# A change to a kernel

A Trainium2 kernel in raw Bass. Each change is traced through the code before it is run; then its result is given, and at the end why.

## The inputs

From the reference program:

~~~python
D_MODEL = 1024
BATCH = 1
SEQ = 256
DEPTH = 2
CTX_LEN = 256
GRID_W = 64
RET_HEADS = 4
RET_DK = 128
RET_DV = 128
RET_W = RET_HEADS * RET_DV
RET_CHUNK = 128
NA_HEADS = 8
NA_DH = 64
NA_W = NA_HEADS * NA_DH
NA_WIN_ROWS = 8
NA_WIN_COLS = 16
NA_ROW_BLOCK = 8
GQA_HEADS = 8
GQA_KV_HEADS = 2
GQA_DH = 64
GQA_W = GQA_HEADS * GQA_DH
GQA_KV_W = GQA_KV_HEADS * GQA_DH
Q_BLOCK = 128
ROPE_THETA = 10000.0
EPS = 1e-6
N_BRANCH = 3
IN_SPLITS = (RET_W, RET_W, RET_W, RET_W, NA_W, NA_W, NA_W, NA_W, GQA_W, GQA_KV_W, GQA_KV_W, GQA_W, N_BRANCH * D_MODEL)
IN_COLS = 4 * RET_W + 4 * NA_W + 2 * GQA_W + 2 * GQA_KV_W + N_BRANCH * D_MODEL
N_MIXERS = 2
N_A = (DEPTH + 1) // 2
N_B = DEPTH // 2
D_FF = 2816
LRU_WIDTH = D_MODEL
LRU_HEADS = 16
LRU_HEAD_DIM = LRU_WIDTH // LRU_HEADS
LRU_C = 8.0
CONV_WIDTH = 4
SG_WIDTH = D_MODEL
SG_HEADS = 8
SG_HEAD_DIM = SG_WIDTH // SG_HEADS
CHUNK = 128
NORM_EPS = 1e-6
_drawn_inputs = setup_inputs
def setup_inputs(seed=0):
    out = dict(first_inputs(seed))
    for name, value in second_inputs(seed + 1).items():
        if name != "x":
            out[name + "_2"] = value
    return out
def setup_inputs(seed=0):
    import zlib
    import numpy as np
    out = dict(_drawn_inputs(seed))
    spreads = {}
    factors = {'norm_w': 2.894,
     'ret_gn_w': 5.487,
     'na_rpb': 8.0,
     'q_norm_w': 8.0,
     'k_norm_w': 8.0,
     'rec_gate_a_b_2': 60.81,
     'rec_gate_x_b_2': 32.919,
     'sg_v_norm_2': 3.601}
    for name, (base, spread) in spreads.items():
        noise = np.random.default_rng([zlib.crc32(name.encode()), seed]).standard_normal(out[name].shape)
        drawn = base * np.exp(spread * noise) if base else spread * noise
        out[name] = jnp.asarray(drawn.astype(out[name].dtype))
    for name, factor in factors.items():
        out[name] = (out[name] * factor).astype(out[name].dtype)
    return out
~~~

## The kernel

This version passes the check below. Parts that the changes do not touch are left out, as marked.

~~~python
from contextlib import ExitStack
import numpy as np
import concourse.bass as bass
from concourse import mybir
F32 = mybir.dt.float32
F32R = mybir.dt.float32r
ALU = mybir.AluOpType
ACT = mybir.ActivationFunctionType
AX_X = mybir.AxisListType.X
P = 128
D = 1024
KC = D // P
SEQ = 256
BOTH = 2 * SEQ
DEPTH = 2
GRID_W = 64
NA_HEADS = 8
DH = 64
D_FF = 2816
FC = D_FF // P
EPS = 1e-6
RAW = 6
# ... lines 23 to 37 stand in the diff
        ada = [("ada", *section, k) for section in ADA_BESIDE for k in range(KC)] if layer == 0 else []
        slots = list(ADA_SLOTS) if layer == 0 else [0] * len(ADA_SLOTS)
        def beside(tile):
            count = slots.pop(0)
            found = [tile] + ada[:count]
            del ada[:count]
            return found
        for c in range(4):
            for n, name in enumerate(("nk", "nv", "nq", "ng")):
                out.append((name, layer, c))
# ... lines 48 to 50 left out
        for q in range(4):
            out += beside(("mg", layer, KC + 2 * q)) + beside(("mg", layer, KC + 2 * q + 1))
            out.append(("w_na_o", layer, q))
        out += beside(("gk", layer, 0)) + beside(("gv", layer, 0))
        for c in range(4):
            out += [("gq", layer, c), ("gg", layer, c)]
            for q in {0: [], 1: [0], 2: [1], 3: [2, 3]}[c]:
# ... lines 58 to 64 stand in the diff
            for i in range(FC - 1):
                ffn += [("ffn_g", layer, f, i + 1), ("ffn_u", layer, f, i + 1), ("ffn_o", layer, f, i)]
            out += ffn + [("ffn_o", layer, f, FC - 1)]
            if f == 0 and layer == 0:
# ... lines 69 to 74 left out
TILES = tile_order()
NT = len(TILES)
SPLIT_TILES = [t for t, tile in enumerate(TILES) if tile[0] != "ada"]
SPLIT_NO = {t: n for n, t in enumerate(SPLIT_TILES)}
NS = len(SPLIT_TILES)
# ... lines 80 to 83 left out
def lay_out_weights(a):
    out = np.empty((NT, P, D), np.float32)
    gqa_rows = np.concatenate(GQA_COLS)
    for t, (kind, layer, *which) in enumerate(TILES):
        n = which[0]
        cols = slice(P * n, P * n + P)
        if kind == "ada":
            out[t] = a["ada_w"][layer][P * which[1]:P * which[1] + P, D * n:D * n + D]
        elif kind in ("gq", "gg"):
            out[t] = column_tile(a["w_in"][layer], IN_AT[kind] + GQA_COLS[n])
        elif kind in IN_AT:
# ... lines 95 to 97 left out
        elif kind in ("w_na_o", "w_ret_o"):
# ... lines 99 to 101 left out
        elif kind in ("ffn_g", "ffn_u"):
# ... lines 103 to 166 left out
def lay_out_bias(rpb):
    pad = np.pad(rpb, ((0, 0), (0, 0), (0, 0), (GRID_W - 16, GRID_W - 16)))
    shifted = np.stack([pad[..., GRID_W - 1 - q:2 * GRID_W - 1 - q] for q in range(GRID_W)], axis=3)
# ... lines 170 to 172 left out
class Step:
    def __init__(self, kind, n, rows=None, m_spread=None, spread=None, chunks=None, first=None, last=None,
# ... lines 175 to 179 left out
                 t_use=None, t_uses=None, tile=None, turn=None, u=None, up=None, what=None):
        self.kind, self.n = kind, n
        self.rows, self.m_spread, self.spread = rows, m_spread, spread
        self.chunks, self.first, self.last, self.units, self.how = chunks, first, last, units, how
        self.add_n, self.at, self.b, self.base = add_n, at, b, base
        self.before, self.bias, self.blocks, self.bn_at = before, bias, blocks, bn_at
        self.br, self.branch, self.c, self.cols = br, branch, c, cols
        self.dc, self.evac, self.f, self.first_half = dc, evac, f, first_half
        self.g, self.gate, self.h, self.half_n = g, gate, h, half_n
        self.hp, self.j, self.job, self.k = hp, j, job, k
        self.key_at, self.keys, self.layer, self.live = key_at, keys, layer, live
        self.m, self.m_n, self.mixer, self.norm = m, m_n, mixer, norm
        self.o_use, self.outs, self.part, self.s_use = o_use, outs, part, s_use
        self.slot, self.src, self.t = slot, src, t
        self.t_use, self.t_uses, self.tile, self.turn = t_use, t_uses, tile, turn
        self.u, self.up, self.what = u, up, what
class Schedule:
    def __init__(self):
# ... lines 198 to 201 left out
        self.split_n = AHEAD
# ... lines 203 to 208 left out
    def count(self, kind):
        n = self.counts.get(kind, 0)
        self.counts[kind] = n + 1
        return n
# ... lines 213 to 216 left out
    def add(self, kind, **fields):
        step = Step(kind=kind, n=self.count(kind), **fields)
        self.steps.append(step)
        return step
    def add_after_split(self, kind, **fields):
        step = Step(kind=kind, n=self.count(kind), **fields)
        self.lagged.append(step)
        return step
    def flush(self):
        self.steps += self.lagged
# ... lines 227 to 234 stand in the diff
            if self.background:
                self.background.pop(0)()
    def drain(self):
        if self.background:
            self.flush()
        while self.background:
            self.fill()
    def later(self, parts, add_step):
        self.due.append([parts, add_step])
    def turn_due(self):
        while self.due:
            self.due.pop(0)[1]()
    def part_done(self):
        for entry in self.due:
            entry[0] -= 1
        while self.due and self.due[0][0] <= 0:
            self.due.pop(0)[1]()
    def product(self, what, src, n, blocks=KC, parts=(3, 3, 2), **fields):
        kind = TILES[self.tile][0]
        assert kind == what, (kind, what, self.tile)
        first_half = blocks < KC and self.half == 0
        job = Step(kind="job", n=self.use("G"), tile=self.tile, src=src, cols=n, blocks=blocks, what=what,
                   first_half=first_half, half_n=self.count("half") if first_half else None, **fields)
# ... lines 258 to 260 left out
        self.flush()
        at = 0
# ... lines 263 to 272 left out
def schedule_layer(s, layer, h_norm):
# ... lines 274 to 334 left out
        after = dict(zip(units, units[1:] + [None]))
# ... lines 336 to 364 left out
        g.bias = s.add("bias", g=g)
# ... lines 366 to 371 left out
    ada = [(section, k) for section in ADA_BESIDE for k in range(KC)] if layer == 0 else []
    slots = list(ADA_SLOTS) if ada else [0] * len(ADA_SLOTS)
    def ada_tiles():
        count = slots.pop(0)
# ... lines 376 to 394 left out
        for dc in (2 * q, 2 * q + 1):
# ... lines 396 to 401 left out
        for i, dc in enumerate((2 * q, 2 * q + 1)):
# ... lines 403 to 413 left out
    def norm_job(name, g, what, n):
# ... lines 415 to 423 left out
        def rotate(st):
            rot = s.add("rotate", norm=st, g=g, what=what, m=s.use("M"))
# ... lines 426 to 448 left out
    s.drain()
    norm = new_norm(s, live if layer == 0 else SEQ)
    for dc in range(KC):
# ... lines 452 to 457 stand in the diff
def ada_tile(s, section, k):
# ... lines 459 to 464 stand in the diff
    if k == KC - 1:
        done = s.section
        done.tile = s.tile - 1
        s.add("ada_rows", u=done)
        def turn():
            done.m = s.use("M")
            s.add("ada_turn", u=done)
        s.later(2, turn)
def new_norm(s, cols, how=None, weight=None):
    return Step("norm", s.count("norm"), cols=cols, how=how, layer=weight, units=[], chunks=[])
def rms(s, norm):
    s.flush()
    norm_mean(s, norm)
    norm_spread(s, norm)
def norm_mean(s, norm):
    norm.m, norm.rows = s.use("M"), s.count("rows")
    s.add("norm_mean", norm=norm)
def norm_spread(s, norm):
    norm.m_spread = s.use("M")
    s.add("norm_spread", norm=norm)
def square(s, norm, k, chunks, up, after_split=False):
    add = s.add_after_split if after_split else s.add
    last = k + chunks == KC
    i = len(norm.units)
    st = add("square", norm=norm, k=k, blocks=chunks, up=up, first=i == 0, last=last, slot=i % 2,
             before=norm.units[i - 2] if i >= 3 else None,
             add_n=s.count("sq_add") if i and not last else None)
    norm.units.append(st)
def follow(s, norm, q, ups, after_split=False):
    if norm.how == "h":
        for k in (2 * q, 2 * q + 1):
            add = s.add_after_split if after_split else s.add
            norm.chunks.append(add("split_x", norm=norm, k=k, up=ups[k], h=s.count("h")))
    square(s, norm, 2 * q, 2, ups[2 * q + 1], after_split)
def normed(s, norm, k):
    split = norm.how == "ada"
# ... lines 501 to 509 stand in the diff
    s.add("prescale", norm=norm, k=k)
def build_schedule():
    s = Schedule()
    norm = new_norm(s, BOTH)
    for k in range(KC):
# ... lines 515 to 529 stand in the diff
    for layer in range(DEPTH):
        norm.how, norm.layer = "ada", layer
        if layer:
            s.add("ada_scale", layer=layer)
            rms(s, norm)
        for k in range(KC):
# ... lines 536 to 543 stand in the diff
    rms(s, norm)
    before, norm = norm, new_norm(s, SEQ, "h", ("ffn1_norm", 0))
    for q in range(KC // 2):
        ups = [normed(s, before, k) for k in (2 * q, 2 * q + 1)]
        follow(s, norm, q, [None] * (2 * q) + ups)
    for layer in range(DEPTH):
        norm = schedule_ffn(s, norm, "h", ("mix_norm", layer))
        mixer = schedule_recurrent if layer == 0 else schedule_spatial
        norm = mixer(s, norm, ("ffn2_norm", layer))
        norm = schedule_ffn(s, norm, *((("h", ("ffn1_norm", 1))) if layer == 0 else ("out", ("final_norm", 0))))
# ... lines 554 to 559 left out
def schedule_ffn(s, norm, how, weight):
    norm.m, norm.rows = s.use("M"), s.count("rows")
    norm.m_spread = s.use("M")
    ffn = s.add("ffn", t=s.tile, norm=norm, job=s.uses["G"], s_use=s.uses["S"])
    s.tile += 3 * FC
    s.split_n += 3 * FC
    after = new_norm(s, SEQ, how, weight)
# ... lines 567 to 634 left out
    norm = new_norm(s, SEQ, "h", weight)
# ... lines 636 to 646 left out
def block_kernel(nc, weights, params, consts, tokens, rpb, gate_a, gate_x, spatial, spatial_b, out):
# ... lines 648 to 650 left out
    with ctx:
        def sb(name, shape, dt=F32, stack=None):
            return (stack or ctx).enter_context(nc.sbuf_tensor(name, shape, dt))
        def sem(name):
            return ctx.enter_context(nc.semaphore(name))
# ... lines 656 to 661 left out
        h_hi = sb("h_hi", [P, KC, BOTH], F32R)
        h_lo = sb("h_lo", [P, KC, BOTH], F32R)
        par = sb("par", [P, NPARAM])
        con = sb("con", [P, NCONST])
        c_silu = sb("c_silu", [P, KC, 32])
        ada = sb("ada", [P, DEPTH, 24, 2])
        ada_a = sb("ada_a", [P, KC, 2])
# ... lines 669 to 676 left out
        rstd = sb("rstd", [P, BOTH])
        scaled = sb("scaled", [P, 2, BOTH])
# ... lines 679 to 690 left out
        bias = hb("bias", [P, 2, 2, 6 * GRID_W])
# ... lines 692 to 716 left out
        ada_rows = [merge_tanh[:, 0, :], bias[:, :, :, :].rearrange("p a b c -> p (a b c)")[:, 0:BOTH]]
# ... lines 718 to 752 left out
        bank = [ctx.enter_context(nc.psum_tensor(f"bank{i}", [P, 512], F32)) for i in range(8)]
        G, S, T, O, M = bank[0:2], bank[2:4], bank[4:6], bank[6], bank[7]
        raw_landed = [sem(f"raw_landed{i}") for i in range(RAW)]
# ... lines 756 to 768 left out
        m_free = sem("m_free")
        par_landed = sem("par_landed")
        con_landed = sem("con_landed")
        tok_landed = [sem(f"tok_landed{i}") for i in range(4)]
# ... lines 773 to 780 stand in the diff
        squared = sem("squared")
        sq_added = sem("sq_added")
        rstd_rows = sem("rstd_rows")
        f_ready = sem("f_ready")
        h_hi_ready = sem("h_hi_ready")
        h_lo_ready = sem("h_lo_ready")
        renormed = sem("renormed")
        a_ready = sem("a_ready")
# ... lines 789 to 847 left out
        def residual_ready(up, k):
            if up.kind == "tokens":
                return tok_landed[up.n], 16
            if up.kind in ("gated_residual", "plain_residual"):
                return evacuated(up.job)
            if up.kind == "normed":
                return renormed, k + 1
            if up.kind == "sg_gelu":
                return v_rows, up.c + 1
# ... lines 857 to 864 stand in the diff
        def rstd_of(norm):
            return scaled[:, 1, 0:SEQ] if norm.how == "v" else rstd[:, 0:norm.cols]
        def g_buf(g, which):
            if which == "q":
# ... lines 869 to 880 left out
        def gated_out(st):
            return (m_free, st.m + 1) if st.g.branch == "ret" else (o_free, st.g.o_use + 1)
        def key_blocks(u):
            return range(u.key_at // P, u.key_at // P + u.keys // P)
        Q_SCALE = {"na": DH ** -0.5, "ret": 1.0}
        K_SCALE = {"na": 1.0, "ret": float(np.float32(P) ** np.float32(-0.5))}
        DECAY = 3 * P
        ffn_bank = [M, T[0], T[1], O]
# ... lines 889 to 893 left out
        def _(sp):
# ... lines 895 to 899 left out
            with sp.Fori(0, full - 1) as r:
                for i in range(RAW):
                    sp.wait_ge(tile_used, r * RAW + (i + 1))
                    sp.dma_start(raw[:, i, :], weights[r * RAW + (RAW + i), :, :]).then_inc(raw_landed[i], 16)
            for t in range(full * RAW, NT):
                sp.wait_ge(tile_used, t - RAW + 1)
                sp.dma_start(raw[:, t % RAW, :], weights[t, :, :]).then_inc(raw_landed[t % RAW], 16)
# ... lines 907 to 912 left out
        def _(pool):
# ... lines 914 to 917 left out
            def bias_step(st):
# ... lines 919 to 922 left out
                pool.dma_start(bias[:, slot, :, :], rpb[g.layer, g.c]).then_inc(bias_landed[slot], 16)
                pool.wait_ge(con_landed, 16)
# ... lines 925 to 944 left out
            def rotate_step(st):
                pool.wait_ge(m_free, st.norm.spread.m + 1)
                pool.tensor_tensor(head_rows[:, st.n % 2, 0:SEQ], head_out[:, st.n % 2, 0:SEQ], C_("cos"), ALU.mult)\
                    .then_inc(cos_ready, 1)
            def merge_step(st):
# ... lines 950 to 953 left out
                pool.tensor_tensor(v, v, branch_sum[:, st.dc % 2, 0:st.cols], ALU.add).then_inc(added, 1)
            def row_rstd_of(m, n):
                pool.wait_ge(m_free, m + 1)
# ... lines 957 to 971 left out
            def ffn_step(st):
# ... lines 973 to 975 left out
                pool.wait_ge(m_free, st.norm.m_spread + 1)
                def scale_silu(i, r=None):
# ... lines 978 to 980 left out
                    pool.tensor_tensor(v, v, rstd[:, 0:SEQ], ALU.mult).then_inc(silu_scaled, 1)
# ... lines 982 to 990 left out
            def mixer_parameters(st):
                if st.n % 2:
                    return
                pool.wait_ge(h_lo_ready, st.norm.chunks[KC - 1].h + 1)
# ... lines 995 to 1024 left out
            for st in steps:
                if st.kind == "scores" and st.u.bias:
# ... lines 1027 to 1030 left out
        def _(act):
# ... lines 1032 to 1034 left out
            act.dma_start(con[:, :], consts).then_inc(con_landed, 16)
# ... lines 1036 to 1042 left out
            nc.scalar.activation(lam[:, 1, :], lam[:, 0, :], ACT.Exp, scale=-1.0).then_inc(set_up_act, 1)
            act.wait_ge(set_up_act, 5)
            act.wait_ge(set_up_dve, 1)
            nc.scalar.activation(lam[:, 0, :], lam[:, 1, :], ACT.Ln, bias=lam[:, 2, 0:1]).then_inc(set_up_act, 1)
            last = {"gate": None, "decay": None}
            def split_step(st):
                split(st.t, None)
            def ada_rows_step(st):
                u = st.u
                if u.n:
                    act.wait_ge(m_full, last["section"].m + 1)
                last["section"] = u
                act.wait_ge(tile_used, u.tile + 1)
                nc.scalar.activation(ada_rows[u.n >= len(ADA_FIRST)], T[u.t_use % 2][:, :], ACT.Copy)\
                    .then_inc(t_free[u.t_use % 2], 1)
            def split(t, r):
                if r is None and t >= NT:
                    return
                base, landed = (0, 0) if r is None else (r * (3 * ROUND), r * (16 * 3 * ROUND // RAW))
                act.wait_ge(raw_landed[t % RAW], landed + 16 * (t // RAW + 1))
                n = SPLIT_NO[t]
                if n >= SPLIT:
                    act.wait_ge(tile_used, base + (SPLIT_TILES[n - SPLIT] + 1))
                nc.scalar.activation(w_hi[:, n % SPLIT, :], raw[:, t % RAW, :], ACT.Copy).then_inc(hi_ready, 1)
            def square_step(st):
# ... lines 1068 to 1071 left out
                src = sg_v[:, st.k:st.k + n, :] if st.norm.how == "v" else x[:, st.k:st.k + n, 0:c]
                nc.scalar.activation(square_of(st).rearrange("p (a b) -> p a b", a=n), src, ACT.Square)\
                    .then_inc(squared, 1)
            def split_x_step(st):
                act.wait_ge(*residual_ready(st.up, st.k))
                nc.scalar.activation(h_hi[:, st.k, 0:SEQ], x[:, st.k, 0:SEQ], ACT.Copy, scale=norm_weight(st.norm, st.k))\
                    .then_inc(h_hi_ready, 1)
            def normed_step(st):
                norm, k = st.norm, st.k
                if norm.how == "out":
                    act.wait_ge(t_full, st.t_use + 1)
                    nc.scalar.activation(rows_out[:, :, P * k:P * k + P],
                                         T[st.t_use % 2][:, 0:SEQ].rearrange("p (t d) -> p t d", t=2), ACT.Copy)\
                        .then_inc(t_free[st.t_use % 2], 1)
                if norm.how != "ada":
                    return
                act.wait_ge(prescaled, KC * norm.layer + k + 1)
                act.wait_ge(a_ready, 2 * norm.layer + 2)
# ... lines 1090 to 1102 stand in the diff
                act.wait_ge(*complete(st.job))
                dst = g_buf(g, "q" if st.what == "query" else "k")
                scale = (Q_SCALE if st.what == "query" else K_SCALE)[g.branch]
                nc.scalar.activation(dst[:, 0, 0:n], G[st.job.n % 2][:, 0:n], ACT.Copy, scale=scale)\
                    .then_inc(qk_hi, 1)
            def rotate_step(st):
                dst, n = g_buf(st.g, "k" if st.what == "key" else "q"), st.norm.cols
                act.wait_ge(rot_sum, st.n + 1)
                nc.scalar.activation(dst[:, 0, 0:n], head_out[:, st.n % 2, 0:n], ACT.Copy).then_inc(rot_hi, 1)
            def value_rows_step(st):
                act.wait_ge(*complete(st.job))
                nc.scalar.activation(stage[:, :], G[st.job.n % 2][:, :], ACT.Copy).then_inc(g_free[st.job.n % 2], 1)
            def gate_step(st):
# ... lines 1116 to 1119 left out
                nc.scalar.activation(half_tanh[:, 0:st.cols], G[st.job.n % 2][:, 0:st.cols], ACT.Tanh, scale=0.5)\
                    .then_inc(th_ready, 1)
            def merge_gate_step(st):
# ... lines 1123 to 1125 left out
                nc.scalar.activation(merge_tanh[:, st.slot, 0:st.cols], G[st.job.n % 2][:, 0:st.cols], ACT.Tanh,
                                     scale=0.5).then_inc(g_free[st.job.n % 2], 1)
# ... lines 1128 to 1133 left out
            def scores_step(st):
                u = st.u
                for hp in range(2):
                    act.wait_ge(max_ready, 2 * u.n + hp + 1)
                    use, i = u.s_use + hp, stat(u, hp)
                    nc.scalar.activation(probs[:, hp, 0:u.keys], S[use % 2][:, 0:u.keys], ACT.Exp,
                                         bias=row_stat[:, 0, i:i + 1], accum_out=row_stat[:, 1, i:i + 1])\
# ... lines 1141 to 1153 left out
            def decay_step(st):
# ... lines 1155 to 1158 left out
                if st.n == 0:
                    act.wait_ge(con_landed, 16)
# ... lines 1161 to 1166 left out
                nc.scalar.activation(decay_s[:, 0, :], abs_dif[:, :], ACT.Exp, scale=lg(0, f)).then_inc(decay_exp, 1)
                nc.scalar.activation(decay_s[:, 1, :], abs_dif[:, :], ACT.Exp, scale=lg(0, b)).then_inc(decay_exp, 1)
# ... lines 1169 to 1181 left out
            def ffn_step(st):
# ... lines 1183 to 1187 left out
                def hid(i, r=None):
                    cnt = 0 if r is None else r * ROUND
                    act.wait_ge(hid_ready, cnt + (FC * f + i + 1))
                    nc.scalar.activation(hid_hi[:, i % 2, :], hidden[:, i % 2, :], ACT.Copy).then_inc(hid_hi_ready, 1)
# ... lines 1192 to 1218 left out
            def rec_decay_step(st):
                act.wait_ge(gates_ready, st.c + 1)
                act.wait_ge(set_up_dve, 9)
                scale = lam[:, 0, st.c:st.c + 1]
                nc.scalar.activation(th[:, st.c, :], g_a[:, st.c, :], ACT.Tanh, scale=scale).then_inc(decays, 1)
                act.wait_ge(decays, 2 * st.c + 1)
                nc.scalar.activation(g_a[:, st.c, :], g_a[:, st.c, :], ACT.Exp, scale=scale).then_inc(decays, 1)
            def rec_root_step(st):
                act.wait_ge(root_in, st.n + 1)
                nc.scalar.activation(th[:, st.c, :], th[:, st.c, :], ACT.Sqrt, scale=-1.0).then_inc(root_out, 1)
# ... lines 1229 to 1232 left out
            def mix_split(c, n):
                act.wait_ge(mix_ready, n + 1)
                nc.scalar.activation(mix_hi[:, c, :], mix_t[:, n % 2, :], ACT.Copy).then_inc(mix_hi_ready, 1)
# ... lines 1236 to 1243 left out
            def sg_turn_step(st):
                act.wait_ge(t_full, st.t_use + 1)
                nc.scalar.activation(sg_vt[:, st.c % 2, :], T[st.t_use % 2][:, 0:SEQ], ACT.Copy)\
                    .then_inc(t_free[st.t_use % 2], 1)
# ... lines 1248 to 1261 left out
        def _(dve):
# ... lines 1263 to 1276 left out
            def split(t, r=None):
# ... lines 1278 to 1281 left out
                dve.tensor_tensor(w_lo[:, t % RAW, :], raw[:, t % RAW, :], w_hi[:, SPLIT_NO[t] % SPLIT, :].bitcast(F32),
                                  ALU.subtract).then_inc(lo_ready, 1)
            def square_step(st):
                if st.first or st.last or not adds_on_dve(st):
                    return
                dve.wait_ge(squared, st.n + 1)
                n = st.blocks * st.norm.cols
                if st.add_n:
# ... lines 1290 to 1298 stand in the diff
                dve.wait_ge(m_full, u.m + 1)
                dve.wait_ge(par_landed, 16)
                b = par[:, at:at + KC].rearrange("p (h c) -> p h c", h=2).unsqueeze(3).to_broadcast([P, 2, 4, 2])
                dst = ada[:, u.layer, KC * u.c:KC * u.c + KC, :].rearrange("p (h c) j -> p h c j", h=2)
                sums = M[:, :].rearrange("p (c q h z) -> p q h c z", c=4, q=2, h=2)
                dve.tensor_tensor(dst, sums[:, 0, :, :, 0:2], b, ALU.add).then_inc(ada_part, 1)
                dve.wait_ge(ada_part, u.n + 1)
                dve.tensor_tensor(dst, sums[:, 1, :, :, 0:2], dst, ALU.add).then_inc(m_free, 1)
# ... lines 1307 to 1309 left out
            def ada_scale_step(st):
                at = PARAM_AT["norm_w"] + KC * st.layer
                dve.wait_ge(m_free, ada_m[st.layer])
                for j in range(2):
                    dve.scalar_tensor_tensor(out=ada_a[:, :, j], in0=ada[:, st.layer, KC:2 * KC, j], scalar=1.0,
                                             in1=par[:, at:at + KC], op0=ALU.add, op1=ALU.mult).then_inc(a_ready, 1)
# ... lines 1316 to 1318 left out
            def norm_spread_step(st):
                norm = st.norm
                dve.wait_ge(m_full, norm.m_spread + 1)
                dve.tensor_copy(rstd_of(norm), M[:, 0:norm.cols]).then_inc(m_free, 1)
            def mean_rows_of(m, rows, n):
# ... lines 1324 to 1326 left out
                dve.tensor_scalar(row_mean[:, 0:n], M[:, 0:n], EPS, None, ALU.add).then_inc(m_free, 1)
            def split_x_step(st):
# ... lines 1329 to 1331 left out
                dve.scalar_tensor_tensor(out=h_lo[:, k, 0:SEQ], in0=x[:, k, 0:SEQ], scalar=norm_weight(st.norm, k),
                                         in1=h_hi[:, k, 0:SEQ].bitcast(F32), op0=ALU.mult, op1=ALU.subtract)\
                    .then_inc(h_lo_ready, 1)
            def scaled_product(st, dst, norm=None):
                if norm is not None:
                    dve.wait_ge(m_free, norm.m_spread + 1)
                dve.wait_ge(*complete(st.job))
                dve.tensor_tensor(dst, G[st.job.n % 2][:, 0:SEQ], rstd[:, 0:SEQ], ALU.mult)\
# ... lines 1340 to 1346 left out
            def normed_step(st):
                norm, k, c = st.norm, st.k, st.norm.cols
                if norm.how == "ada":
                    ada_normed(st)
                    return
                if k == 0:
                    dve.wait_ge(m_free, norm.m_spread + 1)
                if norm.how == "out":
                    if k >= 2:
                        dve.wait_ge(t_full, st.t_use - 1)
                    dve.scalar_tensor_tensor(out=scaled[:, k % 2, 0:c], in0=x[:, k, 0:c], scalar=norm_weight(norm, k),
                                             in1=rstd[:, 0:c], op0=ALU.mult, op1=ALU.mult).then_inc(f_ready, 1)
                    return
                elif norm.how == "residual":
                    dve.scalar_tensor_tensor(out=x[:, k, 0:SEQ], in0=x[:, k, 0:SEQ], scalar=norm_weight(norm, k),
                                             in1=rstd[:, 0:SEQ], op0=ALU.mult, op1=ALU.mult).then_inc(renormed, 1)
                    return
                else:
                    dve.scalar_tensor_tensor(out=sg_v[:, k, :], in0=sg_v[:, k, :], scalar=norm_weight(norm, k),
# ... lines 1366 to 1384 stand in the diff
            def gate_step(st):
                th_count[0] += 1
                dve.wait_ge(th_ready, th_count[0])
# ... lines 1388 to 1394 left out
            def merge_step(st):
# ... lines 1396 to 1400 left out
                dst = m[:, st.dc, 0:c] if st.br == 0 else branch_sum[:, st.dc % 2, 0:c]
                dve.scalar_tensor_tensor(out=dst, in0=merge_tanh[:, st.dc % 2, 0:c], scalar=1.0,
                                         in1=G[st.job.n % 2][:, 0:c], op0=ALU.add, op1=ALU.mult)\
                    .then_inc(g_free[st.job.n % 2], 1)
                if st.br == 2:
                    dve.wait_ge(m_hi_ready, st.m_n + 1)
                    dve.scalar_tensor_tensor(out=m_lo[:, st.dc, 0:c], in0=m[:, st.dc, 0:c], scalar=0.5,
                                             in1=m_hi[:, st.dc, 0:c].bitcast(F32), op0=ALU.mult,
                                             op1=ALU.subtract).then_inc(m_lo_ready, 1)
# ... lines 1410 to 1423 left out
            def evacuate_step(st):
# ... lines 1425 to 1427 left out
                scale = (Q_SCALE if st.what == "query" else K_SCALE)[g.branch]
# ... lines 1429 to 1431 left out
            def scores_step(st):
                u = st.u
                banks = [S[(u.s_use + hp) % 2] for hp in range(2)]
                if u.bias:
                    dve.wait_ge(bias_ready, u.g.bias.n + 1)
# ... lines 1437 to 1460 left out
            def turn_out_step(st):
# ... lines 1462 to 1470 left out
                scale = gn_half[:, 4 * g.layer + g.c:4 * g.layer + g.c + 1] if g.branch == "ret" else 0.5
# ... lines 1472 to 1477 left out
                dve.tensor_tensor(o_lo[o][:, g.c, 0:g.live], gated[:, 0:g.live],
                                  o_hi[o][:, g.c, 0:g.live].bitcast(F32), ALU.subtract).then_inc(o_lo_ready, 1)
# ... lines 1480 to 1506 left out
            def head_spread_step(st):
# ... lines 1508 to 1512 left out
                dve.scalar_tensor_tensor(out=head_out[:, norm.n % 2, 0:n], in0=head_rows[:, norm.n % 2, 0:n], scalar=w,
                                         in1=M[:, 0:n], op0=ALU.mult, op1=ALU.mult).then_inc(m_free, 1)
            def rotate_step(st):
# ... lines 1516 to 1518 left out
                dve.tensor_tensor(head_sq[:, 0:SEQ], M[:, 0:SEQ], C_("sin"), ALU.mult).then_inc(m_free, 1)
                dve.wait_ge(cos_ready, st.n + 1)
                dve.wait_ge(m_free, st.m + 1)
# ... lines 1522 to 1527 left out
            def ffn_step(st):
# ... lines 1529 to 1544 left out
                def low(i, r=None):
                    cnt = 0 if r is None else r * ROUND
                    dve.wait_ge(hid_hi_ready, cnt + (FC * f + i + 1))
                    dve.tensor_tensor(hid_lo[:, i % 2, :], hidden[:, i % 2, :], hid_hi[:, i % 2, :].bitcast(F32),
                                      ALU.subtract).then_inc(hid_lo_ready, 1)
# ... lines 1550 to 1561 left out
                dve.wait_ge(m_free, st.norm.m_spread + 1)
# ... lines 1563 to 1659 left out
        def _(pe):
# ... lines 1661 to 1667 left out
            def product_step(st):
# ... lines 1669 to 1677 left out
                for i in range(st.at, st.at + st.part):
                    if job.src == "h":
                        if job.norm:
                            pe.wait_ge(h_lo_ready, job.norm.chunks[i].h + 1)
# ... lines 1682 to 1687 left out
                    elif job.src == "mix":
# ... lines 1689 to 1698 left out
            def ada_tile_step(st):
                u, k = st.u, st.k
                if k == 0:
                    pe.wait_ge(set_up_act, 2)
                    if u.t_use >= 2:
                        pe.wait_ge(t_free[u.t_use % 2], u.t_use // 2)
                pe.wait_ge(raw_landed[st.tile % RAW], 16 * (st.tile // RAW + 1))
                for j in range(2):
                    strip = 32 * (2 * (k % 2) + j)
                    ins = nc.tensor.matmul(T[u.t_use % 2][strip:strip + 32, :], c_silu[:, k, :],
                                           raw[:, st.tile % RAW, 512 * j:512 * j + 512], start=(k < 2),
                                           stop=(k >= KC - 2), skip_group_check=True)
                    if j == 0 and k == KC - 1:
                        ins.then_inc(t_full, 1)
                ins.then_inc(tile_used, 1)
            def ada_turn_step(st):
                u = st.u
                if u.n == 0:
                    pe.wait_ge(con_landed, 16)
                pe.wait_ge(*t_out(u.t_use))
                pe.wait_ge(m_free, u.m)
                for c in range(4):
                    ins = nc.tensor.transpose(M[:, P * c:P * c + P], ada_rows[u.n >= len(ADA_FIRST)][:, P * c:P * c + P],
                                              ident)
                ins.then_inc(m_full, 1)
            m_waited, mix_waited = [0], [0]
            def m_base(job):
                return 0 if job.tile < TILES.index(("w_out", 1, 0)) else KC
            def norm_mean_step(st):
                norm_mean(st.norm)
            def norm_spread_step(st):
                norm_spread(st.norm)
            def norm_mean(norm):
                c, halves = norm.cols, norm.units[0].blocks
                pe.wait_ge(sq_added, norm.units[-2].add_n + 1)
                pe.wait_ge(squared, norm.units[-1].n + 1)
                squares = [v[:, c * j:c * j + c] for v in (sum_sq, square_of(norm.units[-1])) for j in range(halves)]
                if norm.m:
                    pe.wait_ge(m_free, norm.m)
                for b in range(c // P):
                    for v in squares:
                        ins = nc.tensor.matmul(M[:, b:b + 1], v[:, P * b:P * b + P], C_("ones"),
                                               start=v is squares[0], stop=v is squares[-1])
                ins.then_inc(m_full, 1)
            def norm_spread(norm):
                pe.wait_ge(rstd_rows, norm.rows + 1)
                pe.wait_ge(m_free, norm.m_spread)
                for b in range(norm.cols // P):
                    ins = nc.tensor.matmul(M[:, P * b:P * b + P], row_rstd[:, b:b + 1].to_broadcast([P, P]), ident,
                                           start=True, stop=True)
                ins.then_inc(m_full, 1)
            def normed_step(st):
                if st.norm.how != "out":
                    return
                pe.wait_ge(f_ready, st.f + 1)
                pe.wait_ge(t_free[st.t_use % 2], st.t_use // 2)
                for b in range(2):
                    ins = nc.tensor.transpose(T[st.t_use % 2][:, P * b:P * b + P],
                                              scaled[:, st.k % 2, P * b:P * b + P], ident)
                ins.then_inc(t_full, 1)
            def value_turn_step(st):
                pe.wait_ge(*evacuated(st.evac.job))
                pe.wait_ge(m_free, st.m)
# ... lines 1762 to 1793 left out
            def values_step(st):
                u = st.u
                g = u.g.kv if u.g.branch == "gqa" else u.g
                for hp in range(2):
                    pe.wait_ge(*t_out(u.t_use + hp))
                if u.first and u.g.o_use:
                    pe.wait_ge(o_free, u.g.o_use)
                pe.wait_ge(m_free, g.v_turn.m + 1)
# ... lines 1802 to 1810 left out
            def turn_out_step(st):
# ... lines 1812 to 1815 left out
                pe.wait_ge(m_free, st.m)
# ... lines 1817 to 1830 left out
            def ret_out_step(st):
                g = st.g
                pe.wait_ge(*s_out(g.last_scores.s_use))
                pe.wait_ge(m_free, g.v_turn.m + 1)
# ... lines 1835 to 1843 left out
            def head_norm_step(st):
                pe.wait_ge(*evacuated(st.job))
                pe.wait_ge(m_free, st.m)
# ... lines 1847 to 1850 left out
            def head_spread_step(st):
                pe.wait_ge(rstd_rows, st.norm.rows + 1)
                pe.wait_ge(m_free, st.m)
# ... lines 1854 to 1858 left out
            def rotate_step(st):
                pe.wait_ge(m_free, st.norm.spread.m + 1)
                pe.wait_ge(m_free, st.m)
                nc.tensor.matmul(M[:, 0:SEQ], C_("swap"), head_out[:, st.n % 2, 0:SEQ], start=True, stop=True)\
                    .then_inc(m_full, 1)
            def ffn_step(st):
                f, t0, norm = st.n, st.t, st.norm
                def up(i, which, r=None, first=False):
# ... lines 1867 to 1875 left out
                    for k in range(KC):
                        if first:
                            pe.wait_ge(h_lo_ready, norm.chunks[k].h + 1)
# ... lines 1879 to 1923 left out
            def sg_turn_step(st):
                pe.wait_ge(v_normed, st.c + 1)
                pe.wait_ge(t_free[st.t_use % 2], st.t_use // 2)
# ... lines 1927 to 1930 left out
            def sg_mix_step(st):
                pe.wait_ge(*t_out(st.turn.t_use))
# ... lines 1933 to 1946 left out
def kernel(**inputs):
# ... lines 1948 to 1963 left out
    args = [nc.dram_tensor(f"in_{n}", v.shape, F32, kind="ExternalInput").ap() for n, v in arrays.items()]
    args.append(nc.dram_tensor("out", (SEQ, D), F32, kind="ExternalOutput").ap())
# ... lines 1966 to 1968 left out
~~~

## The check

Each version is built for the chip and then run in the instruction-level simulator with its race detector on. The run must end, and the outputs must be finite and agree with the reference within bounds. A version can fail by a data race, a semaphore race, a deadlock, NaN or inf, wrong values, a read of memory that it has not written, or a refusal by the build. The simulator fills memory that was never written with NaN and refuses most reads of bytes that still belong to an earlier tile.

## Change 1, to the kernel above

~~~diff
--- before.py
+++ after.py
@@ -23,15 +23,15 @@
 SPLIT = 4
 ROUND = 4
 AHEAD = 3
-REACH = 4
 IN_AT = dict(zip(
     "rq rk rv rg nq nk nv ng gq gk gv gg mg".split(),
     np.cumsum([0, 512, 512, 512, 512, 512, 512, 512, 512, 512, 128, 128, 512]).tolist(),
 ))
 GQA_COLS = [np.r_[DH * c:DH * c + DH, DH * (c + 4):DH * (c + 4) + DH] for c in range(4)]
 ADA_FIRST = [(0, 1), (0, 0)]
-ADA_BESIDE = [(0, 2), (1, 0), (1, 1), (1, 2)]
-ADA_SLOTS = [0] * 4 + [1] * 12 + [2] * 10
+ADA_BESIDE = [(0, 2), (1, 0), (1, 1)]
+ADA_LAST = (1, 2)
+ADA_SLOTS = [0] * 4 + [2, 0] * 9 + [2, 2, 2, 0]
 def tile_order():
     out = [("ada", layer, section, k) for layer, section in ADA_FIRST for k in range(KC)]
     for layer in range(DEPTH):
@@ -58,7 +58,10 @@
                 out += [("mg", layer, 2 * q), ("mg", layer, 2 * q + 1), ("w_ret_o", layer, q)]
         for q in range(4):
             out += [("mg", layer, 2 * KC + 2 * q), ("mg", layer, 2 * KC + 2 * q + 1), ("w_gqa_o", layer, q)]
-        out += [("w_out", layer, n) for n in range(KC)]
+        for n in range(KC):
+            out.append(("w_out", layer, n))
+            if layer == 0 and n % 2:
+                out += [("ada", *ADA_LAST, k) for k in (n - 1, n)]
     for layer in range(DEPTH):
         for f in (0, 1):
             ffn = [("ffn_g", layer, f, 0), ("ffn_u", layer, f, 0)]
@@ -227,8 +230,12 @@
         self.lagged = []
     def split_ahead(self, t):
         done = t - sum(tile[0] == "ada" for tile in TILES[:t])
-        while self.split_n < min(NS, done + AHEAD + 1) and SPLIT_TILES[self.split_n] <= t + REACH:
-            self.add("split", t=SPLIT_TILES[self.split_n])
+        while self.split_n < min(NS, done + AHEAD + 1):
+            n = SPLIT_TILES[self.split_n]
+            since = sum(tile[0] != "ada" for tile in TILES[max(n - RAW + 1, 0):t])
+            if n >= RAW and not since and self.split_n > done:
+                break
+            self.add("split", t=n)
             self.split_n += 1
     def fill(self, slots=1):
         for _ in range(slots):
@@ -452,6 +459,9 @@
         job = s.product("w_out", n=live, src="m", norm=None)
         up = s.add("gated_residual", job=job, dc=dc, layer=layer, cols=live)
         square(s, norm, dc, 1, up, after_split=True)
+        if layer == 0 and dc % 2:
+            for k in (dc - 1, dc):
+                ada_tile(s, ADA_LAST, k)
     if layer == 0:
         norm.cols = BOTH
     return norm
@@ -459,6 +469,7 @@
     if k == 0:
         s.section = Step("section", s.count("section"), layer=section[0], c=section[1], t_use=s.use("T"))
     if section not in ADA_FIRST:
+        s.flush()
         s.split_ahead(s.tile)
     s.add("ada_tile", tile=s.tile, u=s.section, k=k)
     s.tile += 1
@@ -501,9 +512,7 @@
     st = s.add("normed", norm=norm, k=k, f=s.count("f") if norm.how == "out" else None,
                h=s.count("h") if split else None, t_use=s.use("T") if norm.how == "out" else None)
     if split:
-        on_act = norm.layer > 0 or k % 2 == 0
-        st.how = "act" if on_act else "dve"
-        st.at = s.count("shift_act" if on_act else "shift_dve")
+        st.at = s.count("shift") if norm.layer else None
     norm.chunks.append(st)
     return st
 def prescale(s, norm, k):
@@ -515,15 +524,15 @@
         square(s, norm, k, 1, Step("tokens", k // 2))
     for k in range(KC):
         ada_tile(s, ADA_FIRST[0], k)
+        if k == 3:
+            norm_mean(s, norm)
+        if k == 5:
+            norm_spread(s, norm)
     for k in range(KC):
         ada_tile(s, ADA_FIRST[1], k)
         if k == 1:
             s.turn_due()
             s.add("ada_scale", layer=0)
-        if k == 3:
-            norm_mean(s, norm)
-        if k == 5:
-            norm_spread(s, norm)
             for i in range(KC):
                 prescale(s, norm, i)
     s.turn_due()
@@ -536,8 +545,8 @@
             if layer:
                 for i in range(3 * k if k < 1 else k + 2, min(k + 3, KC)):
                     prescale(s, norm, i)
-            elif k in (0, 3, 5):
-                s.add("split", t=SPLIT_TILES[(0, 3, 5).index(k)])
+            elif k in (0, 3, 6):
+                s.add("split", t=SPLIT_TILES[(0, 3, 6).index(k)])
             normed(s, norm, k)
         norm = schedule_layer(s, layer, norm)
     norm.how, norm.layer = "residual", ("final_norm_w", 0)
@@ -773,8 +782,7 @@
         c_zero = sem("c_zero")
         ada_part = sem("ada_part")
         prescaled = sem("prescaled")
-        shift_act = sem("shift_act")
-        shift_dve = sem("shift_dve")
+        shifted = sem("shifted")
         set_up_dve = sem("set_up_dve")
         set_up_act = sem("set_up_act")
         set_up_pool = sem("set_up_pool")
@@ -857,8 +865,6 @@
             return ffn_added, up.n + 1
         def adds_on_dve(st):
             return st.norm.n == 0
-        def shifted(st):
-            return m[:, st.k, :] if st.how == "act" else scaled[:, st.at % 2, :]
         def square_of(st):
             n = st.blocks * st.norm.cols
             return sum_sq[:, 0:n] if st.first else square[:, st.slot, 0:n]
@@ -1090,13 +1096,16 @@
                 act.wait_ge(m_free, shift_turn[norm.layer].m + 1)
                 for j in range(2):
                     at = slice(SEQ * j, SEQ * j + SEQ)
-                    ins = nc.scalar.activation((m if st.how == "act" else h_hi)[:, k, at], m[:, k, at], ACT.Identity,
-                                               bias=ada[:, norm.layer, k, j:j + 1], scale=ada_a[:, k, j:j + 1])
-                if st.how == "dve":
+                    if norm.layer:
+                        ins = nc.scalar.activation(m[:, k, at], m[:, k, at], ACT.Identity,
+                                                   bias=ada[:, 1, k, j:j + 1], scale=ada_a[:, k, j:j + 1])
+                    else:
+                        ins = nc.scalar.activation(h_hi[:, k, at], m[:, k, at], ACT.Identity, bias=ada[:, 0, k, j:j + 1])
+                if norm.layer == 0:
                     ins.then_inc(h_hi_ready, 1)
                     return
-                ins.then_inc(shift_act, 1)
-                act.wait_ge(shift_act, st.at + 1)
+                ins.then_inc(shifted, 1)
+                act.wait_ge(shifted, st.at + 1)
                 nc.scalar.activation(h_hi[:, k, :], m[:, k, :], ACT.Copy).then_inc(h_hi_ready, 1)
             def evacuate_step(st):
                 g, n = st.g, st.job.cols
@@ -1290,9 +1299,19 @@
                     dve.wait_ge(sq_added, st.add_n)
                 dve.tensor_tensor(sum_sq[:, 0:n], sum_sq[:, 0:n], square_of(st), ALU.add).then_inc(sq_added, 1)
             def prescale_step(st):
-                if st.k == 0:
-                    dve.wait_ge(m_free, st.norm.m_spread + 1)
-                dve.tensor_tensor(m[:, st.k, :], x[:, st.k, :], rstd[:, :], ALU.mult).then_inc(prescaled, 1)
+                norm, k = st.norm, st.k
+                if k == 0:
+                    dve.wait_ge(m_free, norm.m_spread + 1)
+                    if norm.layer == 0:
+                        dve.wait_ge(a_ready, 2)
+                if norm.layer:
+                    dve.tensor_tensor(m[:, k, :], x[:, k, :], rstd[:, :], ALU.mult).then_inc(prescaled, 1)
+                    return
+                for j in range(2):
+                    at = slice(SEQ * j, SEQ * j + SEQ)
+                    ins = dve.scalar_tensor_tensor(out=m[:, k, at], in0=x[:, k, at], scalar=ada_a[:, k, j:j + 1],
+                                                   in1=rstd[:, at], op0=ALU.mult, op1=ALU.mult)
+                ins.then_inc(prescaled, 1)
             def ada_turn_step(st):
                 u = st.u
                 at = PARAM_AT["ada_b"] + 24 * u.layer + KC * u.c
@@ -1366,19 +1385,16 @@
                                              in1=rstd_of(norm), op0=ALU.mult, op1=ALU.mult).then_inc(v_normed, 1)
             def ada_normed(st):
                 k, layer = st.k, st.norm.layer
-                if st.how == "dve":
-                    if k == 1:
-                        dve.wait_ge(a_ready, 2 * layer + 2)
-                        dve.wait_ge(prescaled, KC * layer + KC)
-                    for j in range(2):
-                        at = slice(SEQ * j, SEQ * j + SEQ)
-                        ins = dve.tensor_scalar(shifted(st)[:, at], m[:, k, at], ada_a[:, k, j:j + 1],
-                                                ada[:, layer, k, j:j + 1], ALU.mult, ALU.add)
-                    ins.then_inc(shift_dve, 1)
-                    dve.wait_ge(shift_dve, st.at + 1)
                 dve.wait_ge(h_hi_ready, st.h + 1)
-                dve.tensor_tensor(h_lo[:, k, :], shifted(st), h_hi[:, k, :].bitcast(F32), ALU.subtract)\
-                    .then_inc(h_lo_ready, 1)
+                if layer:
+                    dve.tensor_tensor(h_lo[:, k, :], m[:, k, :], h_hi[:, k, :].bitcast(F32), ALU.subtract)\
+                        .then_inc(h_lo_ready, 1)
+                    return
+                for j in range(2):
+                    at = slice(SEQ * j, SEQ * j + SEQ)
+                    ins = dve.scalar_tensor_tensor(out=h_lo[:, k, at], in0=m[:, k, at], scalar=ada[:, 0, k, j:j + 1],
+                                                   in1=h_hi[:, k, at].bitcast(F32), op0=ALU.add, op1=ALU.subtract)
+                ins.then_inc(h_lo_ready, 1)
             def value_turn_step(st):
                 dve.wait_ge(m_full, st.m + 1)
                 dve.tensor_copy(g_buf(st.g, "v"), M[:, :].rearrange("p (t d) -> p t d", t=4)).then_inc(m_free, 1)
~~~

### Trace

1. Hunks in diff order.
   - Constants: `REACH` goes. `ADA_BESIDE` drops to 3 sections, `ADA_LAST = (1, 2)` is new, and `ADA_SLOTS` is reshaped.
   - `tile_order`: two ada tiles follow each odd `w_out` of layer 0.
   - `split_ahead`: new stop rule for splits into `w_hi`/`w_lo`.
   - `schedule_layer`: `ada_tile` after each odd `dc`. `ada_tile` flushes first.
   - `normed`: `how` goes, and `at` counts only for layer 1.
   - `build_schedule`: `norm_mean`/`norm_spread` move into the first ada section; prescales move to k == 1 of the second. The third early split moves from k 5 to 6.
   - Semaphore `shifted` replaces `shift_act`/`shift_dve`; the helper `shifted(st)` goes.
   - ACT `normed_step`: layer 0 writes `h_hi` with bias only.
   - DVE `prescale_step`: layer 0 multiplies by `ada_a` as well.
   - DVE `ada_normed`: `h_lo` is computed directly from `m`, `ada`, `h_hi`.

2. Tile counts. Slots: 4 + 18 + 4 = 26 entries, as before (4 + 12 + 10). Their sum is 18 + 6 = 24 = 3 × 8. `ADA_LAST` adds k = 0,1 after n = 1, then 2,3, 4,5, 6,7, and the schedule issues `(dc - 1, dc)` at the same places. There are still 16 + 24 + 8 = 48 ada tiles, so `NT` and the FFN's starting tile keep their values modulo 6 and 4. This matches.

3. Can `split_ahead` block? A split of raw tile n needs tiles 0..n-6 used. At t = 16: done = 0, split_n = 3, n = 19; the slice [14:16] is all ada, so it breaks. At t = 17 tile 19 sees tile 16 in [14:17] and is added, and tile 20 as well. At t = 18 tile 21 follows. Where `since` is nonzero, n-6 lies behind an issued tile. Where split_n equals done, n is at most t + 2 among runs of two ada tiles, so n-6 is at most t-4. The `w_hi` slot wait needs at most split number done-1, already issued. Before the FFN, t+3 sees [t-2, t) non-ada, so the three splits assumed by `s.split_n += 3 * FC` exist. No cycle arises here.

4. New layer 0 arithmetic. Before: (x·rstd)·a + shift. Now `m` = (x·a)·rstd, `h_hi` = round(m + shift), `h_lo` = (m + shift) - `h_hi`. The value is the same up to rounding. `ada_a` is ready for DVE through `dve.wait_ge(a_ready, 2)`; `x` and `rstd` go through `m_free`. ACT waits on `prescaled` k + 1, on `a_ready`, and on `m_free` of the shift turn. DVE `ada_normed` waits on `h_hi_ready`, after ACT saw the shift turn, which orders its read of `ada`. Layer 1 keeps in-place `m` with `shifted` at + 1, and its count starts at 0 for layer 1. These accesses are ordered. The operands are SBUF [P, 256] with [P, 1] scalars, legal on VectorE and ScalarE.

5. M bank order in the prologue. `norm.m` is now 0, `norm.m_spread` 1, and the first section's turn 2, because `turn_due` comes at k == 1 of the second section. PE skips the M wait for m = 0, waits 1 for the spread, and waits 2 for the turn. DVE frees in the same order. `prescale_step` waits `m_free` at 2 and `a_ready` at 2, and `ada_scale` precedes it. The count closes.

6. Which PE waits preceded the moved `norm_mean`? Formerly the second section's k == 1 called `turn_due`, so PE ran `ada_turn_step` with `if u.n == 0: pe.wait_ge(con_landed, 16)`, and `norm_mean` came at k == 3. Now `norm_mean` is issued at k == 3 of the first section, ahead of any `ada_turn`.

7. What does it read? `nc.tensor.matmul(M[:, b:b + 1], v[...], C_("ones"), ...)`, and `norm_spread` reads `ident`. `C_` names slices of the constants, also used as `C_("cos")` by Pool and `C_("swap")`. `con` is filled by `act.dma_start(con[:, :], consts).then_inc(con_landed, 16)`. `norm_mean` is printed whole, and its waits are `sq_added`, `squared` and, for nonzero m, `m_free`. None is `con_landed`.

8. Does another wait order it? PE before it has: `set_up_act` at 2, `raw_landed` for tiles 0..3, then `sq_added` and `squared`. `squared` comes from ACT, whose queue issued the constant DMA; issuing is not completion. The Trainium skill's page "DMA: Bandwidth & Descriptors" says only the full increment of 16 means that the data has landed. The raw tiles' arrival says nothing either, since those DMAs are issued by SP and nothing here orders them with the constants' DMA on ACT's queue. ACT's visible wait on `con_landed` stands in `decay_step` for `st.n == 0`, long after. Pool's stands in `bias_step`, also later. The squares themselves depend on tokens and `x`. Some setup lines of ACT and DVE and the PE prologue are left out. The guards at each engine's first use (PE at `u.n == 0`, ACT at `st.n == 0`) suggest that no earlier wait exists, and no printed line gives an order. So the PE read of `con` and the DMA write of it are unordered.

9. Does `norm_spread` at k == 5 fare better? It waits for `rstd_rows`, which derives from the unguarded mean, and `m_free`. Its read of `ident` has the same hole until the first turn at the second section's k == 1.

10. `ada_rows` for section (1, 2) lives in `bias` slot 0. It is written after the last `w_out` tile of layer 0 and read by PE's transposes, which the schedule defers by two parts into layer 1. Layer 1's first bias has n = 4, slot 0, and Pool fills it by DMA. Formerly all turns ended around gk/gv, before many later merges. Lines 919 to 922 hold Pool's waits and are left out, so this remains a second possible race, undecided.

11. T bank use by (1, 2): `t_use` comes from `s.use("T")` after `s.drain()`, and PE waits on `t_free` when k == 0. No other T user appears in the `w_out` loop, so the bank is not wanted by others while the section is open. `ada_m[1]` must be met before the (1, 2) turn. `ada_m[0]` already had to be met before (0, 2), so it cannot be a maximum over all sections of a layer. That suspicion weakens.

12. Weighing: tile order, splits and the new arithmetic hold. The fault met first is expected at the very start: PE's `norm_mean` consumes `ones` with the `con_landed` wait now behind it, on every schedule. The data would probably have arrived by then, so values may be right, and the race detector should be what reports it. The `bias` overlap comes second and only as a possibility. The forecast is a data race between the constants' DMA and the PE read, unless an unseen setup line carries that wait.

Verdict before the run: it fails with a data race (chance of passing: 22 in 100).

### Result

The version failed with a data race.

~~~text
RaceCondition: Single-core race (core 0)
READ(con) without proper synchronization with prior op WRITE(con) that updates con_landed to 16, but this READ only waited on con_landed >= 0. The prior op is SDMA packets on HWDGE queue of Activation (qActDynamicHW) engines 0,1,2,3,4,5,6,7,8,9,10,11,12,13,14,15 (#3 on engine 0).
Prior Instruction I-674 : ACT DMACopy out=[dt.float32@con_set:[[1219, 128], [1, 1219]]] in=[dt.float32@in_consts_set:[[1219, 128], [1, 1219]]] queue=qActDynamicHW mode=Copy oob_is_err=True cce_op=AluOpType.bypass single_packet=False ant_dge_precooked=True  update:S[con_landed]+=16
Current Instruction I-6790 :  PE Matmult wait:S[squared]>=8 out=[dt.float32@bank7_set:[[512, 128], [1, 1]]] in=[dt.float32@con_set+1216:[[1219, 128], [1, 1]], dt.float32@scaled_set:[[1024, 128], [1, 128]]] start_tensor_calc=True stop_tensor_calc=False tile_size=(128, 128) tile_position=(0, 0) 
~~~

## Trying a fix

Step 8 already found this fault. PE matmul I-6790 reads `C_("ones")` from `con` after waiting for `squared` at 8, so it has seen `con_landed` only at 0, while I-674 on the Activation queue adds 16. The repair must put the wait for 16 before the first `norm_mean` read. Step 10's overlap on `bias` slot 0 is likely and is ordered too.

~~~diff
--- before.py
+++ after.py
@@ -927,4 +927,6 @@
                 if reader[slot] is not None:
                     pool.wait_ge(biased, reader[slot] + 1)
+                if g.layer:
+                    pool.wait_ge(m_free, max(a.u.m for a in steps if a.kind == "ada_turn") + 1)
                 pool.dma_start(bias[:, slot, :, :], rpb[g.layer, g.c]).then_inc(bias_landed[slot], 16)
                 pool.wait_ge(con_landed, 16)
@@ -1750,4 +1752,6 @@
                 pe.wait_ge(squared, norm.units[-1].n + 1)
                 squares = [v[:, c * j:c * j + c] for v in (sum_sq, square_of(norm.units[-1])) for j in range(halves)]
+                if norm.n == 0:
+                    pe.wait_ge(con_landed, 16)
                 if norm.m:
                     pe.wait_ge(m_free, norm.m)
~~~

The constants' transfer is complete before PE's first read, and PE's queue carries that order to `norm_spread` and the turns. Pool fills layer 1's bias only after DVE has evacuated the last `ada_turn`, hence after ACT's write and PE's read of the shared bytes. The new risk is a cycle if that turn needed a later Pool step; a turn due after two parts should not. A fault in left-out lines, such as the count in `ada_m`, remains possible. Chance of passing: 77 in 100.

The patched version passed the check.

The run confirms that the two waits together pass; the patched version was not run on a chip. The wait in `norm_mean` cures the race on `con`. Pool's wait, tested with it and never alone, rests partly on left-out lines. The patch's context prints Pool's earlier wait in `bias_step`, on `biased` for `reader[slot]`, which does not name the turn. Whether something else already orders the load after the turn is not printed, so the wait may be surplus. It holds Pool's queue at the first bias load of layer 1, in slot 0 by step 10's count. The same wait before the later loads is then already met. The moved mean stays.

## Why change 1 failed

The rule is in the Trainium skill's page "DMA: Bandwidth & Descriptors": only the full increment of 16 means that the data has landed. Before the change, the first turn's guard stood ahead of the mean on PE's in-order queue. A chip has the same hole: if the load is late, PE takes stale bytes for `ones`, and the mean is wrong. Whether the load is in fact late was not run on a chip.

The trace in hindsight. The forecast was right, by the real cause. Steps 6 to 8 decided it. Recounted and holding: 26 slots summing to 24, 48 ada tiles, `m` 0, spread 1, turn 2, and splits of tiles 19 and 20 at t = 17, 21 at t = 18.

Step 8 left open a possible earlier wait in the unprinted PE prologue; the message, `con_landed >= 0`, settles that there is none. Step 10 rested on Pool's left-out lines, and the runs do not settle it: the failing run stopped at the race on `con`, and the patched version orders the `bias` overlap as well, so whether it would have raced was not run. Step 11's view of `ada_m` was an inference from left-out code.

To carry over. When a step is scheduled earlier on an engine's queue, list the one-time waits that used to stand ahead of it, such as a guard under `u.n == 0`, and check that each buffer it reads is still covered, by one of them or by another wait that orders the write before the read.
